# A change to a kernel

A Trainium2 kernel in raw Bass. Each change is traced through the code before it is run; then its result is given, and at the end why.

## The inputs

From the reference program:

~~~python
D_MODEL = 1024
BATCH = 1
SEQ = 512
DEPTH = 2
N_A = (DEPTH + 1) // 2
N_B = DEPTH - N_A
GLA_HEADS = 4
QK_DIM = D_MODEL // 2
V_DIM = D_MODEL
DK = QK_DIM // GLA_HEADS
DV = V_DIM // GLA_HEADS
GATE_RANK = 16
GATE_NORMALIZER = 16.0
CHUNK = 64
A_IN_DIM = 2 * QK_DIM + V_DIM + GATE_RANK + V_DIM
SB_HEADS = 16
SB_HEAD_DIM = D_MODEL // SB_HEADS
SB_DIM = SB_HEADS * SB_HEAD_DIM
Q_BLOCK = 128
N_GROUPS = 4
EXPERTS_PER_GROUP = 4
N_EXPERTS = N_GROUPS * EXPERTS_PER_GROUP
TOP_K = 2
D_EXPERT = D_MODEL // 2
RMS_EPS = 1e-6
kernel_name = "yoco_gla_stickbreaking_hmoe"
_drawn_inputs = setup_inputs
def setup_inputs(seed: int = 0) -> dict:
    key = jax.random.key(seed)
    ks = iter(jax.random.split(key, 32))
    f32 = jnp.float32
    def nrm(shape, scale):
        return jax.random.normal(next(ks), shape, f32) * scale
    def gain(shape):
        return 1.0 + 0.01 * jax.random.normal(next(ks), shape, f32)
    D = D_MODEL
    return {
        "x": jax.random.normal(next(ks), (BATCH, SEQ, D), f32),
        "a_norm": gain((N_A, D)),
        "a_w_in": nrm((N_A, D, A_IN_DIM), D ** -0.5),
        "a_w_gk2": nrm((N_A, GATE_RANK, QK_DIM), GATE_RANK ** -0.5),
        "a_b_gk2": nrm((N_A, QK_DIM), 0.01),
        "a_o_norm": gain((N_A, DV)),
        "a_w_out": nrm((N_A, V_DIM, D), V_DIM ** -0.5),
        "kv_norm": gain((D,)),
        "w_kv": nrm((D, 2 * SB_DIM), D ** -0.5),
        "b_norm": gain((N_B, D)),
        "b_w_q": nrm((N_B, D, SB_DIM), D ** -0.5),
        "b_w_out": nrm((N_B, SB_DIM, D), SB_DIM ** -0.5),
        "m_norm": gain((DEPTH, D)),
        "m_w_group": nrm((DEPTH, D, N_GROUPS), D ** -0.5),
        "m_b_group": nrm((DEPTH, N_GROUPS), 0.01),
        "m_w_expert": nrm((DEPTH, D, N_EXPERTS), D ** -0.5),
        "m_b_expert": nrm((DEPTH, N_EXPERTS), 0.01),
        "m_w_gate": nrm((DEPTH, N_EXPERTS, D, D_EXPERT), D ** -0.5),
        "m_w_up": nrm((DEPTH, N_EXPERTS, D, D_EXPERT), D ** -0.5),
        "m_w_down": nrm((DEPTH, N_EXPERTS, D_EXPERT, D), D_EXPERT ** -0.5),
        "final_norm": gain((D,)),
    }
def setup_inputs(seed=0):
    import zlib
    import numpy as np
    out = dict(_drawn_inputs(seed))
    spreads = {}
    factors = {'a_b_gk2': 3.748,
     'kv_norm': 4.57,
     'b_norm': 7.94,
     'm_b_group': 2.79,
     'm_b_expert': 3.998,
     'final_norm': 5.898}
    for name, (base, spread) in spreads.items():
        noise = np.random.default_rng([zlib.crc32(name.encode()), seed]).standard_normal(out[name].shape)
        drawn = base * np.exp(spread * noise) if base else spread * noise
        out[name] = __import__('jax').numpy.asarray(drawn.astype(out[name].dtype))
    for name, factor in factors.items():
        out[name] = (out[name] * factor).astype(out[name].dtype)
    return out
~~~

## The kernel

This version passes the check below. Parts that the changes do not touch are left out, as marked.

~~~python
from contextlib import ExitStack
import concourse.bass as bass
import numpy as np
from concourse import mybir
F32 = mybir.dt.float32
F32R = mybir.dt.float32r
BF16 = mybir.dt.bfloat16
I32 = mybir.dt.int32
U32 = mybir.dt.uint32
ALU = mybir.AluOpType
ACT = mybir.ActivationFunctionType
AX = mybir.AxisListType
P = 128
D = 1024
T = 512
NT = T // P
# ... lines 17 to 19 left out
GH, DK, DV, RANK, CHUNK = 4, 128, 256, 16, 64
# ... lines 21 to 24 left out
NCH = T // CHUNK
SH, SD = 16, 64
ZW = [T - P * i for i in range(NT)]
ZO = [0, T, 2 * T, 2 * T - P]
ZC = 2 * T + 2 * P
ZPARTS = [slice(T, ZC), slice(0, T)]
# ... lines 31 to 39 left out
STEPS_OVER = (T - 1) // CAP
# ... lines 41 to 55 left out
        self.n = self.n + len(instructions)
        self.eng.wait_ge(self.sem, self.n)
def trunk(nc, x, a_norm, a_w_in, a_w_gk2, a_b_gk2, a_o_norm, a_w_out, kv_norm, w_kv, b_norm, b_w_q,
          b_w_out, m_norm, m_w_group, m_b_group, m_w_expert, m_b_expert, m_w_gate, m_w_up, m_w_down,
          final_norm, out):
    with ExitStack() as ctx:
        def sb(name, shape, dt=F32):
            return ctx.enter_context(nc.sbuf_tensor(name, shape, dt))
        def sem(name):
            return ctx.enter_context(nc.semaphore(name))
        rows = nc.dram_tensor("normed_rows", [T, D], F32).ap()
        table = nc.dram_tensor("output_table", [ROWS, D], F32).ap()
        h = sb("h", [P, NT, D])
        xn = sb("xn", [P, NT, D])
        xT_hi = sb("xT_hi", [P, KT, T], F32R)
        xT_lo = sb("xT_lo", [P, KT, T], F32R)
        raw = sb("raw", [P, RAW, BW])
        w_hi = sb("w_hi", [P, SPLIT, BW], F32R)
        w_lo = sb("w_lo", [P, SPLIT, BW], F32R)
        s_hi = sb("s_hi", [P, ZC], F32R)
        s_lo = sb("s_lo", [P, ZC], F32R)
        r_hi = sb("r_hi", [P, KT, NR], F32R)
        r_lo = sb("r_lo", [P, KT, NR], F32R)
        gain = sb("gain", [P, D])
        pad = sb("pad", [P, 14336 + DV])
        zeros = sb("zeros", [P, 256])
        ident = sb("ident", [P, P])
        ident_b = sb("ident_b", [P, P], BF16)
        neg_mask = sb("neg_mask", [P, P], BF16)
        before = sb("before", [P, P], BF16)
        ones_b = sb("ones_b", [P, P], BF16)
        neg_tri = sb("neg_tri", [P, P], F32R)
        neg_one = sb("neg_one", [P, P], F32R)
        lr_raw = sb("lr_raw", [P, KT, RANK])
        bgk = sb("bgk", [P, GH])
        r_raw = sb("r_raw", [P, LAYERS, KT, NR])
        r_bias = sb("r_bias", [P, LAYERS, NR])
        ss = sb("ss", [P, 16])
        ms = sb("ms", [P, 16])
        y0 = sb("y0", [P, 16])
        y1 = sb("y1", [P, 16])
        rstd = sb("rstd", [P, 16])
        decay = sb("decay", [P, GH, NCH])
        w12 = sb("w12", [P, 2, NT])
        pos = sb("pos", [P, 2, NT], U32)
        token = sb("token", [CAP, TILES], U32)
        token_now = sb("token_now", [CAP, 2], U32)
        gainT = sb("gainT", [P, 5 * KT])
        over = sb("over", [1, MAX_OVER + 1], I32)
        def region(start, width):
            return pad[:, start:start + width]
        raw_slots = [raw[:, s, :] for s in range(RAW)] + [
            xn[:, 2 * s:2 * s + 2, :].rearrange("p i n -> p (i n)") for s in range(RAW_E - RAW)]
        hi_slots, lo_slots = ([w[:, s, :] for s in range(SPLIT)] + [
            x_t[:, BK * s:BK * (s + 1), :].rearrange("p k t -> p (k t)") for s in range(SPLIT_E - SPLIT)]
            for w, x_t in ((w_hi, xT_hi), (w_lo, xT_lo)))
        qT = region(0, 2048).rearrange("p (h t) -> p h t", h=GH)
        kT = region(2048, 2048).rearrange("p (h t) -> p h t", h=GH)
        kinv = region(4096, 2048).rearrange("p (h t) -> p h t", h=GH)
        gate = region(6144, 2048).rearrange("p (h t) -> p h t", h=GH)
        lrT = pad[0:RANK, 4096:4096 + T]
        wgk2 = pad[0:RANK, 4096 + T:4096 + 2 * T]
        v = region(8192, 4096).rearrange("p (i n) -> p i n", i=NT)
        state = region(12288, 2048).rearrange("p (b h e) -> p b h e", b=2, h=GH)
        reset = region(12288, T)
        onorm = region(14336, DV)
        sg = region(0, 4096).rearrange("p (i n) -> p i n", i=NT)
        cum = xn[:, 0:2, :].rearrange("p a (b t) -> p (a b) t", b=2)
# ... lines 124 to 130 stand in the diff
        wt = [raw[:, 0, 0:ZC], raw[:, 1, 0:ZC]]
        xg = pad[0:CAP, 0:2 * D].rearrange("p (b n) -> p b n", b=2)
        sil = pad[0:CAP, 2048:2048 + F]
        hid = pad[0:CAP, 2560:2560 + F]
        y_sb = pad[0:CAP, 3072:3072 + D]
        over_raw = region(4096, BW)
        y_rows = [xn[:, i, :] for i in range(NT)] + [
            xT_hi[:, 2 * i:2 * i + 2, :].rearrange("p k t -> p (k t)").bitcast(F32) for i in range(NT)]
        xg_hi, xg_lo = (t[:, 0:KT * CAP].rearrange("p (k c) -> p k c", k=KT) for t in (s_hi, s_lo))
        ht_hi, ht_lo = (t[:, KT * CAP:(KT + BK) * CAP].rearrange("p (k c) -> p k c", k=BK)
                        for t in (s_hi, s_lo))
        lr_hi, lr_lo = (t[:, 0:KT * RANK].rearrange("p (k c) -> p k c", k=KT) for t in (s_hi, s_lo))
        diag = region(13312 + P, NT * P).rearrange("p (i t) -> p i t", i=NT)
        gain_rows = pad[0:5 * KT, 13312:13312 + P]
        free = [6144]
        def scratch(*shape):
            n = int(np.prod(shape))
            free[0] += n
            t = region(free[0] - n, n)
            if len(shape) == 2:
                return t.rearrange("p (a b) -> p a b", b=shape[1])
            return t.rearrange("p (a b c) -> p a b c", b=shape[1], c=shape[2]) if len(shape) == 3 else t
        lg = scratch(NT, NR)
        gd, geq, gv, goh, gneg = (scratch(NT, NG) for _ in range(5))
        em, eq, ev, em2 = (scratch(NT, NE) for _ in range(4))
        oh = scratch(2, NT * NE)
        oh_k = oh.rearrange("p k (i e) -> p (k i) e", e=NE)
        rank, tmp_rank, tmp_base = scratch(2, NT * NE), scratch(2 * NT, NE), scratch(2 * NT, NE)
        gm, gvm, gs, gw, dd, ex, denom, rs = (scratch(NT) for _ in range(8))
        m12, evm = scratch(2, NT), scratch(2, NT)
        cnt, ovn, ovend, ovbase = (scratch(NE) for _ in range(4))
        cnt_over = scratch(NE, STEPS_OVER)
        e_k, rank_k, o_k, base_k, tile_k, row_k, step_k, p_k = (scratch(2 * NT) for _ in range(8))
        rank_over = scratch(2 * NT, STEPS_OVER)
        at_row, at_tile, at_tile_t = scratch(2 * NT, CAP), scratch(2 * NT, TILES), scratch(2 * NT, TILES)
        over_cmp, over_f = scratch(MAX_OVER, NE), scratch(MAX_OVER + 1)
        logitsT = pad[0:NR, 9216:9216 + T]
        desc4 = sb("desc4", [P, NG])
        desc16 = sb("desc16", [P, NE])
        caps = sb("caps", [P, STEPS_OVER])
        index = sb("index", [P, CAP])
        token_id = sb("token_id", [P, NT])
        one16 = sb("one16", [P, NE])
        sel_b = sb("sel_b", [P, NT, NE], BF16)
        ps = ctx.enter_context(nc.psum_tensor("ps", [P, 8, 512], F32))
        psf = ps[:, :, :].rearrange("p b n -> p (b n)")
        def sems(names):
            return {n: sem(n) for n in names.split()}
        x_loaded = [sem(f"x_loaded{i}") for i in range(NT)]
        raw_loaded = [sem(f"raw_loaded{i}") for i in range(RAW_E)]
        out_stored = sem("out_stored")
        A = sems("small_loaded hi_done act_chain ssq_done rs_first xT_hi_done panel_out lr_hi_done "
                 "gate_ln gate_exp ktok_out o_out r_hi_done group_exp second_exp z_exp z_ln L_hi_done "
                 "weights_done oT_hi_done logits_out router_loaded rows_stored")
        V = sems("lo_done dve_chain gains_out ms_ready diag_ready xn_ready xT_lo_done h_added lr_lo_done lr_out gates_in "
                 "gate_abs gate_cum q_dec k_inv gate_toend k_toend att_out state_done og_ready r_lo_done "
                 "group_diff second_diff sel_ready places_ready tokens_ready pos_ready combined z_abs L_done L_lo_done oT_lo_done")
        M = sems("gains_tr blk_used xT_tr lr_done gates_done ktok_tr att_done upd_done inter_done logits_done logits_tr "
                 "ranks_done lists_done z_done sums_done av_done")
        G = sems("consts pool_chain masked sg_ready staged gain_loaded zeroed over_ended")
        gathered = [sem(f"gathered{i}") for i in range(2 * NT)]
        def expert_sems(tag):
            names = "x_loaded0 x_loaded1 x_tr x_hi x_lo silu mul h_tr h_hi h_lo y_out y_stored turn out_seen column column_seen"
            return {n: sem(f"{tag}_{n}") for n in names.split()}
        E = expert_sems("first")
        O = [expert_sems(f"over{l}") for l in range(LAYERS)]
        OW = [{n: sem(f"over{l}_w_{n}") for n in "loaded hi lo used".split()}
              for l in range(LAYERS)]
        block = ctx.enter_context(nc.Block())
        ve, se, te, ge = nc.vector, nc.scalar, nc.tensor, nc.gpsimd
        def number(c, g=0):
            return 12 * g + c
        def expert_part(c):
            return c % L_BLOCKS - A_BLOCKS, c // L_BLOCKS
        def raw_slot(c):
            e = expert_part(c)[0]
            return e % RAW_E if e >= 0 else (e + A_BLOCKS) % RAW
        def raw_loads(c, g=0):
            e, layer = expert_part(c)
            both = (NE * E_BLOCKS // RAW_E, A_BLOCKS // RAW if raw_slot(c) < RAW else 0)
            n = sum(both) * layer + (e // RAW_E + both[1] if e >= 0 else (e + A_BLOCKS) // RAW)
            return 16 * (12 // RAW_E * g + (n + 1))
        def raw_before(c):
            e = expert_part(c)[0]
            return c - (RAW_E if e >= RAW or e < RAW - A_BLOCKS else RAW)
        def split_slot(c):
            e = expert_part(c)[0]
            return e % SPLIT_E if e >= 0 else (e + A_BLOCKS) % SPLIT
        def split_before(c):
            e = expert_part(c)[0]
            return c - (SPLIT_E if e >= SPLIT or e < SPLIT - A_BLOCKS else SPLIT)
        def panel(w, col, k0):
            return w[k0 * P:(k0 + BK) * P, col:col + BN].rearrange("(k p) n -> p k n", p=P)
        a_cols = [0, QK, 2 * QK, 2 * QK + BN, G0, G0 + BN]
        halves = (0, BK)
        streams = [[panel(a_w_in[0], c, k0) for c in a_cols for k0 in halves]
                   + [panel(a_w_out[0], c, k0) for c in (0, BN) for k0 in halves],
                   [panel(w_kv, c, k0) for c in range(0, 2 * D, BN) for k0 in halves]
                   + [panel(b_w_q[0], c, k0) for c in (0, BN) for k0 in halves]
                   + [panel(b_w_out[0], c, k0) for c in (0, BN) for k0 in halves]]
        def expert_block(layer, kind, e, half):
            w = {"g": m_w_gate, "u": m_w_up, "d": m_w_down}[kind][layer]
            w = w[bass.ds(e, 1), :, :].rearrange("o k n -> (o k) n")
            if kind == "d":
                return w[:, half * BN:(half + 1) * BN].rearrange("(k p) n -> p k n", p=P)
            return w[half * BK * P:(half + 1) * BK * P, :].rearrange("(k p) n -> p k n", p=P)
        def blocks_of(layer):
            return layer * L_BLOCKS + A_BLOCKS
        PAIRS = (NE - 2) // 2
        LAST = 4 + E_BLOCKS * (NE - 2)
        def panel_banks(p):
            return slice(4 * (p % 2), 4 * (p % 2) + 4)
        def z_of(r):
# ... lines 244 to 252 left out
        def over_loop(eng, layer, tile):
# ... lines 254 to 260 left out
            if eng.engine != pool_engine.engine:
                eng.wait_ge(G["over_ended"], layer + 1)
        @block.sync
        def _(sp):
# ... lines 265 to 272 left out
            for layer in range(LAYERS):
# ... lines 274 to 276 left out
                for n, (kind, half) in enumerate((k, f) for k in "gu" for f in (0, 1)):
                    if layer and n == 0:
                        sp.wait_ge(M["av_done"], SH)
# ... lines 280 to 297 left out
        def _(act):
# ... lines 299 to 406 left out
            def experts(layer):
# ... lines 408 to 441 left out
                def tile(j):
                    act.wait_ge(S["turn"], j + 1)
                    e = act.value_load(over[0:1, bass.ds(j, 1)], min_val=0, max_val=NE - 1)
# ... lines 445 to 463 left out
            def router(layer):
                act.wait_ge(M["logits_done"], layer + 1)
                se.copy(logitsT, ps[0:NR, 7, :]).then_inc(A["logits_out"], 1)
                for i in range(NT):
                    act.wait_ge(V["xn_ready"], NT * layer + i + 1)
                    act.dma_start(rows[i * P:(i + 1) * P, :], xn[:, i, :]).then_inc(A["rows_stored"], 16)
# ... lines 470 to 491 left out
            for q in (4, 5):
                split(B + 2 * q + 2)
                panel_out(8 + q, B + 2 * q + 1, qT1[:, 4 * (q - 4):4 * (q - 3), :], scale=SD ** -0.5)
# ... lines 495 to 511 left out
            def oT_hi(q, b):
                act.wait_ge(M["av_done"], 2 * q + 2)
                se.copy(xT_hi[:, bass.ds(q, 1), :].rearrange("p o t -> p (o t)"), ps[:, 6 + b, :]).then_inc(A["oT_hi_done"], 1)
# ... lines 515 to 517 left out
            def head(hd, r, pair, reuse=True, more=2):
# ... lines 519 to 523 left out
                if r % 2:
                    oT_hi(pair, r // 2)
# ... lines 526 to 543 left out
        def _(dve):
# ... lines 545 to 550 left out
            def refine(width):
# ... lines 552 to 554 left out
                link(ve.tensor_tensor(b, a, a, ALU.mult))
                link(ve.tensor_tensor(b, b, m, ALU.mult))
                link(ve.tensor_scalar(b, b, -0.5, 1.5, ALU.mult, ALU.add))
                link(ve.tensor_tensor(o, a, b, ALU.mult))
            def norm_scale(event):
                dve.wait_ge(A["ssq_done"], NT * (event + 1))
                ve.tensor_scalar(ms[:, 0:NT], ss[:, 0:NT], 1.0 / D, EPS, ALU.mult, ALU.add).then_inc(V["ms_ready"], 1)
                refine(NT)
            def diagonals():
                for i in range(NT):
                    ve.tensor_scalar(diag[:, i, :], ident[:, :], rstd[:, i:i + 1], None, ALU.mult).then_inc(V["diag_ready"], 1)
            def normed(use, tiles=range(NT)):
                dve.wait_ge(G["gain_loaded"], 16 * (use + 1))
                for i in tiles:
                    ve.scalar_tensor_tensor(xn[:, i, :], h[:, i, :], rstd[:, i:i + 1], gain[:, :],
                                            ALU.mult, ALU.mult).then_inc(V["xn_ready"], 1)
            def transposed_lo(turn, gain_no=None):
                for k in range(KT):
# ... lines 573 to 576 left out
                    else:
                        n = KT * gain_no + k
                        ve.scalar_tensor_tensor(xT_lo[:, k, :], ps[:, k % 4, :], gainT[:, n:n + 1], xT_hi[:, k, :],
                                                ALU.mult, ALU.subtract).then_inc(V["xT_lo_done"], 1)
# ... lines 581 to 602 left out
            ve.scalar_tensor_tensor(cum, gate, -1.0, gate, ALU.mult, ALU.max).then_inc(V["gate_abs"], 1)
            dve.wait_ge(A["gate_ln"], 2)
            link(ve.scalar_tensor_tensor(gate, gate, 0.0, cum, ALU.min, ALU.subtract))
            for i in range(GH):
                ve.tensor_tensor_scan(cum[:, i, :], reset, gate[:, i, :], 0.0, ALU.mult, ALU.add).then_inc(V["gate_cum"], 1)
# ... lines 608 to 610 left out
            ve.tensor_tensor(qT, qT, gate, ALU.mult).then_inc(V["q_dec"], 1)
# ... lines 612 to 614 left out
            ve.tensor_tensor(gate_c, cum_c[:, :, CHUNK - 1:CHUNK].broadcast_to([P, GH * NCH, CHUNK]), cum_c,
# ... lines 616 to 620 left out
            ve.tensor_tensor(kinv, kT, kinv, ALU.mult).then_inc(V["k_inv"], 1)
            split(5)
            dve.wait_ge(A["gate_exp"], 3)
            ve.tensor_tensor(kT, kT, gate, ALU.mult).then_inc(V["k_toend"], 1)
# ... lines 625 to 628 left out
            for c in range(NCH - 1):
# ... lines 630 to 636 left out
                else:
                    dve.wait_ge(V["state_done"], GH * c)
                    for i in range(GH):
                        ve.scalar_tensor_tensor(s1[:, i, :], s0[:, i, :], decay[:, i, c:c + 1], u[:, i, :],
                                                ALU.mult, ALU.add).then_inc(V["state_done"], 1)
            o_sq = kinv[:, 0:2, :].rearrange("p a t -> p (a t)")
            for i in range(NT):
                dve.wait_ge(A["o_out"], i + 1)
                link(ve.tensor_tensor(o_sq, xn[:, i, :], xn[:, i, :], ALU.mult))
                link(ve.tensor_reduce(ss[:, GH * i:GH * i + GH], o_sq.rearrange("p (h e) -> p h e", h=GH), AX.X, ALU.add))
            ve.tensor_scalar(ms[:, 0:NT * GH], ss[:, 0:NT * GH], 1.0 / DV, EPS, ALU.mult, ALU.add).then_inc(V["ms_ready"], 1)
# ... lines 648 to 650 left out
            dve.wait_ge(G["sg_ready"], 1)
            for i in range(NT):
                for j in range(GH):
                    o = xn[:, i, DV * j:DV * (j + 1)]
                    ins = ve.scalar_tensor_tensor(o, o, rstd[:, GH * i + j:GH * i + j + 1],
                                                  sg[:, i, DV * j:DV * (j + 1)], ALU.mult, ALU.mult)
# ... lines 657 to 669 left out
            def mul(S, i, reuse=True):
# ... lines 671 to 673 left out
                ve.tensor_tensor(hid, sil, ps[0:CAP, 1, :], ALU.mult).then_inc(S["mul"], 1)
# ... lines 675 to 715 left out
            def over4(a, n):
                return a.unsqueeze(2).broadcast_to([P, NT, n])
            def per_expert(a):
                return a.unsqueeze(1).broadcast_to([P, NT, NE])
# ... lines 720 to 722 left out
            def router(layer):
# ... lines 724 to 726 left out
                link(tt(lg, ps[:, 6, 0:NT * NR].rearrange("p (i e) -> p i e", i=NT),
                        r_bias[:, layer, :].unsqueeze(1).broadcast_to([P, NT, NR]), ALU.add))
# ... lines 729 to 732 left out
                link(tt(gv, geq, desc4[:, :].unsqueeze(1).broadcast_to([P, NT, NG]), ALU.mult))
# ... lines 734 to 737 left out
                def each_expert(t, i):
                    return t[:, i, :].unsqueeze(2).broadcast_to([P, NG, EG])
                link(ts(gneg, goh, 1e30, -1e30, ALU.mult, ALU.add),
                     *[tt(by_group(em, i), lg[:, i, NG:NR].rearrange("p (g e) -> p g e", g=NG), each_expert(goh, i), ALU.mult)
                       for i in range(NT)])
                link(*[tt(by_group(em, i), by_group(em, i), each_expert(gneg, i), ALU.add) for i in range(NT)])
                def first_max(src, k):
# ... lines 745 to 747 left out
                    link(tt(ev, eq, per_expert(desc16[:, :]), ALU.mult))
# ... lines 749 to 752 left out
                link(stt(em2, oh1, -2e30, em, ALU.mult, ALU.add))
# ... lines 754 to 760 left out
                link(ve.tensor_copy(cnt, ps[:, 5, NT * NE:(NT + 1) * NE]),
                     tt(tmp_rank.rearrange(by_choice, k=2), oh, rank_e.unsqueeze(1).broadcast_to([P, 2, NT * NE]), ALU.mult))
                link(red(rank_k, tmp_rank, AX.X, ALU.add),
                     tt(cnt_over, cnt.unsqueeze(2).broadcast_to([P, NE, STEPS_OVER]),
                        caps[:, :].unsqueeze(1).broadcast_to([P, NE, STEPS_OVER]), ALU.is_gt))
                link(red(ovn, cnt_over, AX.X, ALU.add),
                     tt(rank_over, rank_k.unsqueeze(2).broadcast_to([P, 2 * NT, STEPS_OVER]),
                        caps[:, :].unsqueeze(1).broadcast_to([P, 2 * NT, STEPS_OVER]), ALU.is_ge))
                link(ve.tensor_tensor_scan(ovend, one16[:, :], ovn, 0.0, ALU.mult, ALU.add),
                     red(o_k, rank_over, AX.X, ALU.add),
                     ts(e_k, evm.rearrange("p k i -> p (k i)"), -1.0, float(NE), ALU.mult, ALU.add))
                link(tt(ovbase, ovend, ovn, ALU.subtract),
                     stt(row_k, o_k, -float(CAP), rank_k, ALU.mult, ALU.add),
                     ts(step_k, o_k, 0.0, None, ALU.is_gt))
                link(tt(tmp_base, oh_k, ovbase.unsqueeze(1).broadcast_to([P, 2 * NT, NE]), ALU.mult),
                     tt(at_row, index[:, :].unsqueeze(1).broadcast_to([P, 2 * NT, CAP]),
                        row_k.unsqueeze(2).broadcast_to([P, 2 * NT, CAP]), ALU.is_equal))
# ... lines 778 to 780 left out
                link(tt(base_k, base_k, step_k, ALU.mult))
                link(tt(tile_k, base_k, e_k, ALU.add))
                link(tt(at_tile, index[:, 0:TILES].unsqueeze(1).broadcast_to([P, 2 * NT, TILES]),
                        tile_k.unsqueeze(2).broadcast_to([P, 2 * NT, TILES]), ALU.is_equal))
                for k in range(2):
                    half = slice(NT * k, NT * (k + 1))
                    tt(at_tile_t[:, half, :], at_tile[:, half, :],
                       token_id[:, :].unsqueeze(2).broadcast_to([P, NT, TILES]), ALU.mult).then_inc(V["places_ready"], 1)
                link(stt(p_k, tile_k, float(CAP), row_k, ALU.mult, ALU.add),
                     tt(over_cmp, ovend.unsqueeze(1).broadcast_to([P, MAX_OVER, NE]),
                        index[:, 0:MAX_OVER].unsqueeze(2).broadcast_to([P, MAX_OVER, NE]), ALU.is_le))
# ... lines 792 to 804 left out
                link(tt(w12[:, 0, :], rs, gw, ALU.mult))
                link(tt(w12[:, 1, :], w12[:, 0, :], ex, ALU.mult))
            def combine(layer):
                for i in range(NT):
                    for k in range(2):
# ... lines 810 to 813 left out
                        ve.scalar_tensor_tensor(h[:, i, :], y_rows[n], w12[:, k, i:i + 1], h[:, i, :],
                                                ALU.mult, ALU.add).then_inc(V["combined"], 1)
# ... lines 816 to 834 left out
            def log_om(hd, r):
                for p, cols in enumerate(ZPARTS):
                    dve.wait_ge(M["z_done"], 2 * hd + (p + 1))
# ... lines 838 to 847 left out
            def oT_lo(q, b):
                dve.wait_ge(A["oT_hi_done"], q + 1)
                hi, lo = (t[:, bass.ds(q, 1), :].rearrange("p o t -> p (o t)") for t in (xT_hi, xT_lo))
# ... lines 851 to 854 left out
            def head(hd, r, pair, more=2):
# ... lines 856 to 859 left out
                if r % 2:
                    oT_lo(pair, r // 2)
# ... lines 862 to 884 left out
        def _(pe):
            def three(o, a_hi, a_lo, b_hi, b_lo, start, stop):
                te.matmul(o, a_hi, b_hi, start=start, stop=False)
                te.matmul(o, a_hi, b_lo, start=False, stop=False)
                return te.matmul(o, a_lo, b_hi, start=False, stop=stop)
            def transposed(turn, event=None, use=lambda k: None):
                if event is not None:
                    pe.wait_ge(V["diag_ready"], NT * (event + 1))
                for k in range(KT):
                    if k >= 4:
                        pe.wait_ge(V["xT_lo_done"], KT * turn + k - 3)
                    for i in range(NT):
                        o, cols = ps[:, k % 4, P * i:P * (i + 1)], slice(P * k, P * (k + 1))
                        if event is None:
                            ins = te.transpose(o, xn[:, i, cols], ident[:, :])
                        else:
                            ins = te.matmul(o, h[:, i, cols], diag[:, i, :], start=True, stop=True)
# ... lines 902 to 907 left out
            def dense(p, c, feature_major):
                for n in (0, 1):
                    pe.wait_ge(V["lo_done"], c + n + 1)
                    for kk in range(BK):
                        k = BK * n + kk
                        for j in range(4):
                            part = slice(P * j, P * (j + 1))
                            wide = slice(BN * kk, BN * (kk + 1))
                            cols = slice(BN * kk + P * j, BN * kk + P * (j + 1))
# ... lines 917 to 924 left out
            pe.wait_ge(G["consts"], 1)
            pe.wait_ge(A["small_loaded"], 16 * SMALL)
            te.transpose(ps[:, 7, 0:5 * KT], gain_rows, ident[0:5 * KT, 0:5 * KT]).then_inc(M["gains_tr"], 1)
# ... lines 928 to 936 left out
            for i in range(GH):
                ins = te.matmul(ps[:, 4 + i, :], wgk2[:, DK * i:DK * (i + 1)], lrT, start=True, stop=True)
# ... lines 939 to 948 left out
            for i in range(NT):
                for j in range(GH):
                    ins = te.transpose(ps[:, i, P * j:P * (j + 1)], kT[:, j, P * i:P * (i + 1)], ident[:, :])
# ... lines 952 to 954 left out
            for i in range(NT):
                for j in range(GH):
                    t = slice(P * i, P * (i + 1))
                    ins = te.matmul(ps[:, 4 + i, P * j:P * (j + 1)], kinv[:, j, t], qT[:, j, t], start=True, stop=True)
# ... lines 959 to 962 left out
            for i in range(NT):
                for c in (2 * i, 2 * i + 1):
# ... lines 965 to 968 left out
                    rows = slice(CHUNK * (c % 2), CHUNK * (c % 2 + 1))
                    for j in range(GH):
                        a = 1024 * (c % 2) + DV * j
                        ins = te.matmul(psf[:, a:a + DV], ktok[rows, i, DK * j:DK * (j + 1)],
                                        v[rows, i, DV * j:DV * (j + 1)], start=True, stop=True)
                    ins.then_inc(M["upd_done"], 1)
                if i == 0:
                    pe.wait_ge(G["masked"], 2)
# ... lines 977 to 979 left out
                for j in range(GH):
                    te.matmul(psf[:, o0 + DV * j:o0 + DV * (j + 1)], att[:, i, P * j:P * (j + 1)],
                              v[:, i, DV * j:DV * (j + 1)], start=j % 2 == 0, stop=True, skip_group_check=True)
                for c in (2 * i, 2 * i + 1):
# ... lines 984 to 986 left out
                    rows = slice(CHUNK * (c % 2), CHUNK * (c % 2 + 1))
                    for j in range(GH):
                        ins = te.matmul(psf[rows, o0 + DV * j:o0 + DV * (j + 1)],
# ... lines 990 to 999 left out
            def x_transposed(S, i, slot, loads, reuse=True):
                pe.wait_ge((S["x_loaded0"], S["x_loaded1"])[slot], 16 * loads)
                for f in (0, 1):
                    if reuse:
                        pe.wait_ge(S["x_lo"], 2 * i + (f - 1))
                    for k in range(4):
                        ins = te.transpose(ps[:, 4 + f, CAP * k:CAP * (k + 1)],
                                           xg[:, slot, P * (4 * f + k):P * (4 * f + k + 1)], ident[0:CAP, 0:CAP])
                    ins.then_inc(S["x_tr"], 1)
            def up_block(which, half, slot, used):
                for kk in range(BK):
                    k = BK * half + kk
                    wide = slice(BN * kk, BN * (kk + 1))
# ... lines 1013 to 1015 left out
            def down_block(half, slot, used):
                for kk in range(BK):
                    wide = slice(BN * kk, BN * (kk + 1))
# ... lines 1019 to 1021 left out
            def h_transposed(S, i, reuse=True):
# ... lines 1023 to 1025 left out
                for k in range(BK):
                    ins = te.transpose(ps[:, 6, CAP * k:CAP * (k + 1)], hid[:, P * k:P * (k + 1)], ident[0:CAP, 0:CAP])
# ... lines 1028 to 1049 left out
                with pe.Fori(0, PAIRS) as g:
                    for k in range(2):
                        i, c = 2 * g + (I + 1 + k), B + 4 + E_BLOCKS * k
                        up(i, c, g)
                        x_transposed(E, i + 1, k, g + (first_load + 1))
                        down(i - 1, c + 4, g)
                        h_transposed(E, i)
                i, c = I + NE - 1, B + LAST
                up(i, c)
                down(i - 1, c + 4)
                h_transposed(E, i)
                down(i, c + 6)
                S, W = O[layer], OW[layer]
                def tile(j):
                    pe.wait_ge(E["y_out"], NE * (layer + 1))
                    pe.wait_ge(S["turn"], j + 1)
                    x_transposed(S, j, 0, j + 1, False)
                    pe.wait_ge(S["x_lo"], 2 * j + 2)
                    for b in range(6):
                        pe.wait_ge(W["lo"], 6 * j + (b + 1))
                        if b == 4:
                            pe.wait_ge(S["h_lo"], j + 1)
                        if b < 4:
                            up_block(b // 2, b % 2, b % SPLIT, W["used"])
                        else:
                            down_block(b - 4, b % SPLIT, W["used"])
                        if b == 3:
                            h_transposed(S, j, False)
                over_loop(pe, layer, tile)
            def logits(k):
                ins = three(ps[0:NR, 7, :], r_hi[:, k, :], r_lo[:, k, :], xT_hi[:, k, :], xT_lo[:, k, :],
                            start=k == 0, stop=k == KT - 1)
                if k == KT - 1:
                    ins.then_inc(M["logits_done"], 1)
            def router(layer):
                pe.wait_ge(A["logits_out"], layer + 1)
                for i in range(NT):
                    ins = te.transpose(ps[:, 6, NR * i:NR * (i + 1)], logitsT[:, P * i:P * (i + 1)], ident[0:NR, 0:NR])
                ins.then_inc(M["logits_tr"], 1)
                pe.wait_ge(V["sel_ready"], layer + 1)
                for i in range(NT):
                    o = ps[:, 5, NE * i:NE * (i + 1)]
                    for j in range(i):
                        te.matmul(o, ones_b[:, :], sel_b[:, j, :], start=j == 0, stop=False)
                    te.matmul(o, before[:, :], sel_b[:, i, :], start=i == 0, stop=True)
                o = ps[:, 5, NE * NT:NE * (NT + 1)]
                for j in range(NT):
                    ins = te.matmul(o, ones_b[:, :], sel_b[:, j, :], start=j == 0, stop=j == NT - 1)
                ins.then_inc(M["ranks_done"], 1)
                pe.wait_ge(V["places_ready"], 2 * layer + 2)
                for n in range(2 * NT):
                    ins = te.matmul(ps[0:CAP, 4, 0:TILES], at_row[:, n, :], at_tile_t[:, n, :], start=n == 0,
                                    stop=n == 2 * NT - 1)
                ins.then_inc(M["lists_done"], 1)
            pe.wait_ge(V["r_lo_done"], 1)
            transposed(2, 1, logits)
            router(0)
            experts(0)
            B = L_BLOCKS
            transposed(3, 2)
            dense(8, B, True)
            dense(9, B + 2, True)
            pe.wait_ge(A["panel_out"], 7)
            dense(10, B + 4, False)
            pe.wait_ge(A["panel_out"], 8)
            dense(11, B + 6, False)
            pe.wait_ge(A["panel_out"], 9)
            transposed(4, 2)
            dense(12, B + 8, True)
# ... lines 1119 to 1132 stand in the diff
                                        skip_group_check=True)
                    ins.then_inc(M["z_done"], 1)
            def sums(hd, r):
                for p, blocks in enumerate(ZBLOCKS):
                    pe.wait_ge(V["L_lo_done"], 2 * hd + (p + 1))
                    for i in sorted(blocks):
                        for j in range(NT - 1, i - 1, -1):
                            o = z_of(r)[:, ZO[i] + P * (j - i):ZO[i] + ZW[i]]
                            for part in (s_hi, s_lo):
                                ins = te.matmul(o, (neg_tri if i == j else neg_one)[:, :], part[:, ZO[j]:ZO[j] + ZW[j]],
                                                start=False, stop=True, skip_group_check=True)
# ... lines 1144 to 1150 stand in the diff
                for j in range(NT):
                    ins = te.matmul(ps[rows, 6 + b, P * j:T], vst[:, b, j, SD * r:SD * (r + 1)],
                                    wt[r][:, ZO[j]:ZO[j] + ZW[j]], start=j == 0, stop=j == NT - 1,
                                    skip_group_check=True)
                ins.then_inc(M["av_done"], 1)
            scores(0, 0, 0, 0, False)
            scores(1, 1, 0, 0, False)
            def head(hd, r, pair, reuse=True, more=True):
                sums(hd, r % 2)
                if more:
                    scores(hd + 2, r % 2, (r // 2 + 1) % 2, pair + 1)
                values(hd, r % 2, r // 2, pair, reuse)
            for hd in range(4):
                head(hd, hd, hd // 2, False)
            with pe.Fori(1, 3) as g:
                for r in range(4):
                    head(4 * g + r, r, 2 * g + r // 2)
            for hd in range(12, 16):
                head(hd, hd - 12, hd // 2, more=hd < 14)
            pe.wait_ge(V["oT_lo_done"], 8)
            dense(14, B + 12, False)
            dense(15, B + 14, False)
            pe.wait_ge(V["r_lo_done"], 2)
            transposed(5, 3, logits)
            router(1)
            experts(1)
        @block.gpsimd
        def _(pool):
            link = Chain(pool, G["pool_chain"])
            gains = [m_norm[0], m_norm[1], final_norm]
            def load_gain(use):
                if use:
                    pool.wait_ge(V["xn_ready"], NT * use)
                pool.dma_start(gain[:, :], gains[use].partition_broadcast(P)).then_inc(G["gain_loaded"], 16)
            ge.memset(zeros[:, :], 0.0)
            def select(dst, src, op, fill, step, channel, base=0):
                return ge.affine_select(out=dst, in_=src, compare_op=op, fill=fill, base=base,
                                        pattern=[[step, dst.shape[-1]]], channel_multiplier=channel)
            for t, val in ((ident, 0.0), (ident_b, 0.0), (neg_mask, 0.0), (before, 1.0), (ones_b, 1.0), (one16, 1.0)):
                ge.memset(t[:, :], val)
            ge.memset(neg_tri[:, :].bitcast(F32), -1.0)
            ge.memset(neg_one[:, :].bitcast(F32), -1.0)
            link(ge.memset(reset, 1.0))
            select(ident[:, :], ident[:, :], ALU.not_equal, 1.0, -1, 1)
            select(ident_b[:, :], ident_b[:, :], ALU.not_equal, 1.0, -1, 1)
            select(neg_mask[:, :], neg_mask[:, :], ALU.is_gt, -1e30, 1, -1)
            select(before[:, :], before[:, :], ALU.is_gt, 0.0, 1, -1)
            select(neg_tri[:, :], neg_tri[:, :].bitcast(F32), ALU.is_ge, 0.0, -1, 1)
            ge.memset(reset.rearrange("p (c t) -> p c t", t=CHUNK)[:, :, 0:1], 0.0)
            for t, step, base, channel in ((desc4, -1, NG, 0), (desc16, -1, NE, 0), (caps, CAP, CAP, 0),
                                           (index, 1, 0, 0), (token_id, P, 0, 1)):
                last = ge.iota(t[:, :], pattern=[[step, t.shape[-1]]], base=base, channel_multiplier=channel,
                               allow_small_or_imprecise_dtypes=True)
            last.then_inc(G["consts"], 1)
            load_gain(0)
            pool.wait_ge(A["panel_out"], 1)
            zero_row = zeros[0:CAP, :].unsqueeze(1).broadcast_to([CAP, D // 256, 256])
            with pool.Fori(0, MAX_OVER) as i:
                pool.dma_start(table[bass.ds((i + NE) * CAP, CAP), :].rearrange("p (r n) -> p r n", n=256),
                               zero_row).then_inc(G["zeroed"], 16)
            pool.wait_ge(V["att_out"], 1)
            att3 = kT.rearrange("p h t -> p (h t)").rearrange("p (a q) -> p a q", q=P)
            ge.affine_select(out=att3, in_=att3, compare_op=ALU.is_ge, fill=0.0, base=0,
                             pattern=[[0, NT * GH], [1, P]], channel_multiplier=-1).then_inc(G["masked"], 1)
            pool.wait_ge(G["masked"], 1)
            ge.memset(att3[0:CHUNK, :, CHUNK:P], 0.0).then_inc(G["masked"], 1)
            pool.wait_ge(A["panel_out"], 6)
            sg3 = sg.rearrange("p i (j e) -> p (i j) e", e=DV)
            ge.tensor_tensor(sg3, sg3, onorm.unsqueeze(1).broadcast_to([P, NT * GH, DV]), ALU.mult).then_inc(G["sg_ready"], 1)
            def experts(layer):
                I = NE * layer
                def gather(S, column, slot):
                    pool.indirect_dma_start(out=xg[:, slot, :], out_offset=None, in_=rows,
                                            in_offset=bass.IndirectOffsetOnAxis(ap=column, axis=0)).then_inc((S["x_loaded0"], S["x_loaded1"])[slot], 16)
                def column_copy(S, tile, slot):
                    ge.tensor_copy(token_now[:, slot:slot + 1], token[:, bass.ds(tile, 1)]).then_inc(S["column"], 1)
                pool.wait_ge(V["tokens_ready"], layer + 1)
# ... lines 1228 to 1234 stand in the diff
                    for k in range(2):
                        i = 2 * g + (1 + k)
                        pool.wait_ge(E["x_tr"], 2 * i + 2 * I)
                        column_copy(E, i + 1, k)
                        pool.wait_ge(E["column"], i + (NE - 2) * layer)
                        pool.sem_inc(E["column_seen"], 1)
                        gather(E, token_now[:, k:k + 1], k)
                        pool.wait_ge(E["y_out"], i + I)
                        store(E, (i - 1) * CAP)
                for i in (NE - 2, NE - 1):
                    pool.wait_ge(E["y_out"], I + i + 1)
                    store(E, i * CAP)
                pool.wait_ge(E["y_stored"], 16 * (I + NE))
                S = O[layer]
                def tile(j):
                    column_copy(S, j + NE, 0)
                    pool.wait_ge(S["column"], j + 1)
                    pool.sem_inc(S["column_seen"], 1)
                    gather(S, token_now[:, 0:1], 0)
                    pool.wait_ge(S["y_out"], j + 1)
                    pool.sem_inc(S["out_seen"], 1)
                    store(S, (j + NE) * CAP)
                    pool.wait_ge(S["y_stored"], 16 * j + 16)
                    pool.sem_inc(S["turn"], 1)
                pool.sem_inc(S["turn"], 1)
                over_loop(pool, layer, tile)
                pool.sem_inc(G["over_ended"], 1)
                for i in range(NT):
                    for k in range(2):
                        n = 2 * i + k
# ... lines 1265 to 1274 stand in the diff
                stage_qk(q, q)
                stage_v(q, q)
            with pool.Fori(1, 4) as g:
                for b in range(2):
                    pool.wait_ge(M["z_done"], 8 * g + (4 * b - 4))
# ... lines 1280 to 1285 stand in the diff
        "m_w_up", "m_w_down", "final_norm"]
def kernel(**inputs):
    import numpy as np
    import concourse.bacc as bacc
    from concourse.bass_utils import run_bass_kernel_spmd
    nc = bacc.Bacc("TRN2", target_bir_lowering=False, num_devices=1)
    arrays, args = {}, []
    for name in _INS:
        a = np.ascontiguousarray(inputs[name])
        arrays[f"in_{name}"] = a
        args.append(nc.dram_tensor(f"in_{name}", a.shape, mybir.dt.from_np(a.dtype), kind="ExternalInput").ap())
    args.append(nc.dram_tensor("out_h", [1, T, D], F32, kind="ExternalOutput").ap())
    trunk(nc, *args)
    return run_bass_kernel_spmd(nc, [arrays], core_ids=[0]).results[0]["out_h"]
~~~

## The check

Each version is built for the chip and then run in the instruction-level simulator with its race detector on. The run must end, and the outputs must be finite and agree with the reference within bounds. A version can fail by a data race, a semaphore race, a deadlock, NaN or inf, wrong values, a read of memory that it has not written, or a refusal by the build. The simulator fills memory that was never written with NaN and refuses most reads of bytes that still belong to an earlier tile. The race detector takes semaphore waits and drains, with what follows from them, as order. Queue order serves between TensorE's matmuls and transposes, except in the row-tile case below; on another engine it does not order a compute instruction's write after an earlier compute instruction's read, whatever the distance. It also counts as data races, when nothing orders them, two engines on one PSUM bank and 32-partition quadrant, reads included; two matmuls from different row tiles of one tiling mode into one bank and quadrant; and two Pool instructions in which different Q7 cores both read or both write the same 16 partitions, the cores being counted from each operand's start partition. A wait on an engine's compute instruction covers its earlier compute instructions. Most reads of SBUF or PSUM bytes last written under another tensor's name are refused, padding included.

## Change 1, to the kernel above

~~~diff
--- before.py
+++ after.py
@@ -124,7 +124,8 @@
         kT1 = region(0, 4096).rearrange("p (q t) -> p q t", q=KT)
         qT1 = region(4096, 4096).rearrange("p (q t) -> p q t", q=KT)
         kst = region(12288, 2 * T).rearrange("p (b t) -> p b t", b=2)
-        qst = region(12288 + 2 * T, 2 * T).rearrange("p (b t) -> p b t", b=2)
+        qst = [region(12288 + 2 * T, 2 * T).rearrange("p (b t) -> p b t", b=2),
+               gain[:, :].rearrange("p (b t) -> p b t", b=2)]
         xnf = xn[:, :, :].rearrange("p i n -> p (i n)")
         vst = xnf[:, 2 * ZC:2 * ZC + 2 * T].rearrange("p (b i e) -> p b i e", b=2, i=NT)
         zt = [xnf[:, 0:ZC], xnf[:, ZC:2 * ZC]]
@@ -1119,14 +1120,13 @@
             pe.wait_ge(A["panel_out"], 10)
             dense(13, B + 10, True)
             def scores(hd, r, b, pair, reuse=True):
-                pe.wait_ge(G["staged"], 3 * pair + 2)
-                rows = slice(SD * r, SD * (r + 1))
+                pe.wait_ge(G["staged"], 4 * pair + 3)
                 for p, blocks in enumerate(ZBLOCKS):
                     if reuse:
                         pe.wait_ge(A["weights_done"], 2 * hd + (p - 3))
                     for i in blocks:
                         z = z_of(r)[:, ZO[i]:ZO[i] + ZW[i]]
-                        te.matmul(z, kst[rows, b, P * i:P * (i + 1)], qst[rows, b, P * i:T], start=i != 3, stop=True,
+                        te.matmul(z, kst[:, b, P * i:P * (i + 1)], qst[r][:, b, P * i:T], start=i != 3, stop=True,
                                   skip_group_check=True)
                     for i in blocks:
                         ins = te.matmul(z_of(r)[:, ZO[i]:ZO[i] + P], ident_b[:, :], neg_mask[:, :], start=False, stop=True,
@@ -1144,7 +1144,7 @@
                     ins.then_inc(M["sums_done"], 1)
             def values(hd, r, b, pair, reuse=True):
                 pe.wait_ge(A["weights_done"], 2 * hd + 2)
-                pe.wait_ge(G["staged"], 3 * pair + 3)
+                pe.wait_ge(G["staged"], 4 * pair + 4)
                 if reuse:
                     pe.wait_ge(V["oT_lo_done"], pair - 1)
                 rows = slice(SD * r, SD * (r + 1))
@@ -1228,7 +1228,8 @@
                 pool.wait_ge(A["rows_stored"], 16 * NT * (layer + 1))
                 for slot in (0, 1):
                     gather(E, token[:, slot:slot + 1], slot)
-                load_gain(layer + 1)
+                if layer:
+                    load_gain(2)
                 def store(S, row):
                     pool.dma_start(table[bass.ds(row, CAP), :], y_sb).then_inc(S["y_stored"], 16)
                 with pool.Fori(0, PAIRS) as g:
@@ -1265,10 +1266,15 @@
                         pool.indirect_dma_start(out=y_rows[n], out_offset=None, in_=table,
                                                 in_offset=bass.IndirectOffsetOnAxis(ap=pos[:, k, i:i + 1], axis=0)).then_inc(gathered[n], 16)
             experts(0)
+            ge.memset(qst[0][SD:P, :, :], 0.0)
+            link(ge.memset(qst[1][0:SD, :, :], 0.0))
             pool.wait_ge(A["panel_out"], 12)
             def stage_qk(q, b):
                 ge.tensor_copy(kst[:, b, :], kT1[:, bass.ds(q, 1), :].rearrange("p o t -> p (o t)")).then_inc(G["staged"], 1)
-                ge.tensor_copy(qst[:, b, :], qT1[:, bass.ds(q, 1), :].rearrange("p o t -> p (o t)")).then_inc(G["staged"], 1)
+                for r in range(2):
+                    rows = slice(SD * r, SD * (r + 1))
+                    ge.tensor_copy(qst[r][rows, b, :],
+                                   qT1[rows, bass.ds(q, 1), :].rearrange("p o t -> p (o t)")).then_inc(G["staged"], 1)
             def stage_v(q, b):
                 ge.tensor_copy(vst[:, b, :, :], v[:, :, bass.ds(q * P, P)]).then_inc(G["staged"], 1)
             for q in (0, 1):
@@ -1280,6 +1286,8 @@
                     stage_qk(2 * g + b, b)
                     pool.wait_ge(M["av_done"], 4 * g + (2 * b - 2))
                     stage_v(2 * g + b, b)
+            pool.wait_ge(M["z_done"], 2 * SH)
+            load_gain(1)
             experts(1)
 _INS = ["x", "a_norm", "a_w_in", "a_w_gk2", "a_b_gk2", "a_o_norm", "a_w_out", "kv_norm", "w_kv", "b_norm",
         "b_w_q", "b_w_out", "m_norm", "m_w_group", "m_b_group", "m_w_expert", "m_b_expert", "m_w_gate",
~~~

### Trace

1. The diff in order.
- `qst` becomes a list: `qst[0]` is `region(12288 + 2 * T, 2 * T)`, and `qst[1]` is all of `gain`.
- `scores`: the wait goes from `3 * pair + 2` to `4 * pair + 3`; the matmul now takes all 128 partitions of `kst` and `qst[r]`.
- `values`: the wait becomes `4 * pair + 4`.
- Pool `experts`: `load_gain(layer + 1)` becomes `load_gain(2)`, only in layer 1.
- After `experts(0)`: a memset of `qst[0][64:128]`, and a linked memset of `qst[1][0:64]`, both before `pool.wait_ge(A["panel_out"], 12)`.
- `stage_qk`: three copies, each with a `staged` increment.
- After the staging loop: a wait on `z_done` for 2 * SH = 32, then `load_gain(1)`.

2. Shapes. `gain` is [128, 1024], and (b t) with b = 2 gives t = 512 = T. `kst` covers pad columns 12288 to 13311 and `qst[0]` covers 13312 to 14335. `onorm` starts at 14336, so it is not touched. No new allocation is made.

3. Arithmetic of the padded contraction. For r = 0, rows 0..63 hold the head's queries and rows 64..127 must be zero. For r = 1 the halves swap. `kst` has all 128 rows, holding both heads. The product equals the old one only while the padding rows of both tensors remain zero from their memset to the last `scores`. Steps 7 and 8 test that.

4. `staged` counts. A pair adds k, q0, q1 and v, which is 4. Pair 0: `scores` waits 3, `values` waits 4. Pair 1: 7 and 8. Pair 7: 31 and 32. Pool stages pairs 0 and 1, then pairs 2 to 7 in the loop, 32 increments in all. For g = 1, b = 0 the reuse wait is `z_done` >= 4, which is pair 0's two heads times two parts. For g = 3, b = 1 it is 24, which is heads 0..11, or pairs 0..5, before pair 7 reuses slot 1. The counts close.

5. Is `gain` free when Pool clears it? The last reader is `normed(0)`, which increments `xn_ready`. ACT waits on `NT * layer + i + 1` before each `rows` store, and Pool waits for `A["rows_stored"]` at `16 * NT * (layer + 1)`. That chain orders the reads before the memset. The earlier DMA into `gain` is waited for by `normed` itself.

6. Is `gain` restored in time? `load_gain(1)` follows `z_done` >= 32, so every `scores` matmul has read `qst[1]`, and those matmuls waited on the copies. `normed(1)` waits for `gain_loaded` at 32. That value comes only from this load, because `load_gain(2)` comes later and waits `xn_ready` 8. No cycle appears: the z matmuls do not need the second gain.

7. Who else uses columns 13312 to 14335? `gain_rows` is there at the very start only. `diag = region(13312 + P, NT * P)` covers 13440 to 13951, wholly inside `qst[0]`, on all 128 partitions. DVE writes it with `ve.tensor_scalar(diag[:, i, :], ident[:, :], rstd[:, i:i + 1], ...)`, and PE reads it in `te.matmul(o, h[:, i, cols], diag[:, i, :], ...)`. After `experts(0)`, PE runs `transposed(3, 2)` and `transposed(4, 2)`, both with event 2, waiting for `diag_ready` at NT * 3 = 12. So event 2's diagonals are made between the end of layer 0's experts and the attention projections. The call site of `diagonals()` in DVE is left out, but the PE wait requires its third use by then.

8. Does anything order the new memset against them? Pool issues the eight `indirect_dma_start` gathers into `y_rows`, then `ge.memset(qst[0][SD:P, :, :], 0.0)` at once. The following `link` waits only for Pool's own memset. The combined `h` depends on the `gathered` DMAs, whose completion carries no order for a memset issued after them on Pool. The first wait that would cover the diagonal reads is `pool.wait_ge(A["panel_out"], 12)`: PE reaches `dense(12, ...)` after `transposed(4, 2)`. It stands after the memset. DVE's printed waits for event 2 (`ssq_done`) name no Pool increment from after the gathers, and `staged` comes later still. Hence Pool's write to partitions 64..127, columns 13440 to 13951, is unordered with DVE's write of the same bytes and with PE's reads.

9. The effect on values. On the likely schedule the memset lands while gathers are still in flight, and `diag` is then written over it. Partitions 64..127 of `qst[0]` then keep `rstd` on the diagonals in columns 128 to 639. `stage_qk` fills only rows 0..63 of `qst[0]`, so even heads would add stray key terms. On a late memset the transposes would lose rows instead. Either outcome is finite and wrong, but the unordered pair is present whichever comes first.

10. Pool neighbours in `stage_qk`. The `kst` copy starts at partition 0 on 128 partitions, so cores 4..7 serve 64..127. The `qst[1]` copy starts at 64, so by count from the start partition cores 0..3 write 64..127, and the source is read likewise. No wait stands between the two. The check's rule on different Q7 cores writing the same 16 partitions makes this a second race. The Trainium skill, in "GPSIMD Engine Reference", states that consecutive Pool instructions are not a barrier between Q7 cores.

11. Remaining places. The scores matmul stays fp32, with 128 rows on both operands and output in the same banks; the `start` pattern is unchanged. `load_gain(2)` in layer 1 waits for `xn_ready` 8, which precedes it through `rows_stored`. These close.

12. Weighing. The memset against `diag` is met first, just after layer 0's experts, and has no ordering on any schedule. The Q7 core conflict comes later, at the first staging. The wrong scores would show only at the output comparison. The forecast is a data race on the pad region shared by `qst[0]` and `diag`.

Verdict before the run: it fails with a data race (chance of passing: 3 in 100).

### Result

The version failed with a data race.

~~~text
RaceCondition: Single-core race (core 0)
WRITE(pad) without proper synchronization with prior op WRITE(pad) which is Pool instruction #95, but this WRITE is only synchronized with Pool instructions through #82.
Prior Instruction I-7093 :  PL Memset out=[dt.float32@pad_set+947200:[[14592, 64], [1, 1024]]] mode=Const constant=0 
Current Instruction I-2367 : DVE TensorScalarPtr wait:S[dve_chain]>=84 out=[dt.float32@pad_set+13440:[[14592, 128], [1, 128]]] in=[dt.float32@ident_set:[[128, 128], [1, 128]], dt.float32@rstd_set:[[16, 128], [1, 1]]] op0=AluOpType.mult reverse0=False op1=AluOpType.bypass reverse1=False apply_transpose=False is_tensor_scalar_addr=False is_scalar_tensor_tensor=False is_tensor_tensor_scan=False negate_second_output=False  update:S[diag_ready]++1
~~~

## Trying a fix

Step 8 found it: Pool #95 clears `qst[0]` at 947200 = 64 * 14592 + 13312; DVE writes `diag` at 13440, synchronized only through Pool #82. The memsets belong after `panel_out` 12. Step 10's unordered start-64 copy needs `staged` waits on both sides.

~~~diff
--- before.py
+++ after.py
@@ -1267,7 +1267,7 @@
                                                 in_offset=bass.IndirectOffsetOnAxis(ap=pos[:, k, i:i + 1], axis=0)).then_inc(gathered[n], 16)
             experts(0)
+            pool.wait_ge(A["panel_out"], 12)
             ge.memset(qst[0][SD:P, :, :], 0.0)
             link(ge.memset(qst[1][0:SD, :, :], 0.0))
-            pool.wait_ge(A["panel_out"], 12)
             def stage_qk(q, b):
                 ge.tensor_copy(kst[:, b, :], kT1[:, bass.ds(q, 1), :].rearrange("p o t -> p (o t)")).then_inc(G["staged"], 1)
@@ -1276,4 +1276,5 @@
                     ge.tensor_copy(qst[r][rows, b, :],
                                    qT1[rows, bass.ds(q, 1), :].rearrange("p o t -> p (o t)")).then_inc(G["staged"], 1)
+                    pool.wait_ge(G["staged"], 4 * q + (2 + r))
             def stage_v(q, b):
                 ge.tensor_copy(vst[:, b, :, :], v[:, :, bass.ds(q * P, P)]).then_inc(G["staged"], 1)
~~~

The `panel_out` 12 wait that guarded the old `qst` writes now guards the memsets, and `link` finishes them before staging. Waits at 4 * q + 2 and 4 * q + 3 isolate the copy that starts at partition 64; both counts come from earlier Pool copies, so no deadlock follows. `load_gain(1)` still waits for `z_done` 32. The remaining risk is a hidden ordering fault around `gain` or left-out code; passing is likely. Chance of passing: 88 in 100.

The patched version passed the check.

The run confirms the patch as a whole; no run tested the `staged` waits alone, and the patched version was not run on a chip. Both orders are cured: the clears follow the last use of event 2's diagonals, and the copy that starts at partition 64 stands between waits. The zero-padded contraction stays whole. Given up are the early clear beside the attention projections and the unwaited run of staging copies on Pool.

## Why change 1 failed

The deciding rule is the check's: cross-engine order comes from semaphore waits and drains, with what follows from them. Before the change, the first write of `qst` stood after `pool.wait_ge(A["panel_out"], 12)`. That count needs `dense(13, ...)`, which PE issues after `transposed(4, 2)`, so the same overlap with `diag` was safe. The body of `panel_out` is left out; what count 12 stands for is inferred from its printed calls and from PE's waits on that semaphore.

The same fault could give wrong results on a chip: the Trainium skill, in "Trainium Architecture — The Big Picture", calls unsynced concurrent access to the same memory a real hazard.

The trace in hindsight. The trace's forecast was right. Steps 7 and 8 decided it: `diag` lies inside `qst[0]`, and "the first wait that would cover the diagonal reads" stands after the memset. Step 7 infers the third use of `diagonals()` from PE's wait, its call site being left out. Its list of the users of columns 13312 to 14335 is incomplete: `state`, `region(12288, 2048)`, covers them all. The message does not name that view. Step 8 speaks only of DVE's printed waits; the message settles that doubt.

Step 9's wrong values were not seen in a run, since the race was reported first. Step 10's second race follows from the check's Q7 rule, but no run reported it; the patched version puts waits around that copy.

To carry over. When a change writes a buffer ahead of the wait that used to precede its first write, list every other view of the same bytes and check that each use of those views is ordered either before the early write or after the last need of what it wrote. For Pool operands that start at different partitions, also check which Q7 cores serve the partitions they share with unwaited neighbours.
